# Batched A·Bᵀ: moving load issue to the Scalar queue, all stores to the Sync queue, load gating to GpSimd, with the Scalar loop unrolled

A Trainium2 kernel in Tile, reviewed for correctness before it was run.

## The reference

~~~python
import numpy as np
def setup_inputs():
    batch, m, k, n = 16, 512, 512, 512
    return {
        "a": np.random.randn(batch, m, k).astype(np.float32),
        "b": np.random.randn(batch, n, k).astype(np.float32),
    }
def reference(a: np.ndarray, b: np.ndarray) -> np.ndarray:
    return np.matmul(a, b.transpose(0, 2, 1)).astype(np.float32)
import numpy as _np_drawn
_drawn = setup_inputs
def setup_inputs():
    _np_drawn.random.seed(41569602)
    return _drawn()
~~~

## The kernel before

This version passed the check below.

~~~python
from contextlib import ExitStack
import concourse.bass as bass
import concourse.tile as tile
from concourse import bass_utils, mybir
from concourse._compat import with_exitstack
from concourse.masks import make_identity
@with_exitstack
def kernel_body(
    ctx: ExitStack,
    tc: tile.TileContext,
    a: bass.AP,
    b: bass.AP,
    out: bass.AP,
):
    nc = tc.nc
    P = 128
    batch, M, K = a.shape
    _, N, _ = b.shape
    J = M // P
    KO = K // P
    HP = P // 2
    HK = K // 2
    pairs = batch // 2
    f32 = mybir.dt.float32
    bf16 = mybir.dt.bfloat16
    NL = 7
    NO = 7
    STORES = "SSSSOSOSOSSOOOOOO"
    SW = 5
    LATE = {11: (8, 9), 13: (10, 11), 15: (12, 13)}
    def sbuf(name, shape, dtype):
        return ctx.enter_context(nc.sbuf_tensor(name, shape, dtype))
    def sem(name):
        return tc.alloc_semaphore(name)
    with tc.tile_critical(no_gpsimd_drain=True):
        ident = sbuf("ident", [P, P], bf16)
        one = sbuf("one", [P, 1], f32)
        ld = sbuf("ld", [P, NL, 2 * J, K], f32)
        ha, wa, hb, wb = (
            sbuf(name, [P, 2 * J, HK], bf16) for name in ("ha", "wa", "hb", "wb")
        )
        ta = sbuf("ta", [P, KO, 2 * J * P], bf16)
        tb = sbuf("tb", [P, KO, 2 * J * P], bf16)
        ob = sbuf("ob", [P, NO, J, N], f32)
        tp = ctx.enter_context(nc.psum_tensor("tp", [P, 4, 2 * J, P], bf16))
        ps = ctx.enter_context(nc.psum_tensor("ps", [P, 4, N], f32))
        s_set = sem("s_set")
        s_ld = [sem(f"s_ld{i}") for i in range(NL)]
        s_st = [sem(f"s_st{i}") for i in range(SW)]
        s_go = sem("s_go")
        s_of = sem("s_of")
        s_cd = sem("s_cd")
        s_wa = sem("s_wa")
        s_wb = sem("s_wb")
        s_ca = sem("s_ca")
        s_cb = sem("s_cb")
        s_da = sem("s_da")
        s_ta = sem("s_ta")
        s_tb = sem("s_tb")
        s_ea = sem("s_ea")
        s_eb = sem("s_eb")
        s_mm = sem("s_mm")
        s_pv = sem("s_pv")
        s_out = sem("s_out")
        nc.gpsimd.memset(ident[:], 0.0).then_inc(s_set, 1)
        nc.gpsimd.wait_ge(s_set, 1)
        nc.gpsimd.affine_select(
            out=ident[:], in_=ident[:], compare_op=mybir.AluOpType.not_equal, fill=1.0,
            base=0, pattern=[[-1, P]], channel_multiplier=1,
        ).then_inc(s_set, 1)
        def load(n, engine=nc.sync):
            u, slot = n // 2, n % NL
            src = (a if n % 2 == 0 else b)[2 * u:2 * u + 2].rearrange(
                "e (p j) k -> (e p) j k", j=2 * J
            )
            if n >= NL:
                nc.sync.wait_ge(s_cd, n - NL + 2)
            engine.dma_start(ld[:, slot], src).then_inc(s_ld[slot], 16)
        def landed(n):
            if n < STORES.count("S"):
                return s_st[n % SW], 16 * (n // SW + 1)
            slot = (n - STORES.count("S") + 2) % NL
            return s_ld[slot], 16 * (len(range(slot, 2 * pairs, NL)) + 1 + (n - STORES.count("S") >= NL))
        def store(n):
            engine = nc.gpsimd if n < STORES.count("S") else nc.sync
            engine.wait_ge(s_out, n + 1)
            engine.dma_start(
                out[n].rearrange("(p j) n -> p j n", j=J), ob[:, n % NO]
            ).then_inc(landed(n)[0], 16)
        load(0)
        load(1, nc.scalar)
        for n in range(2, NL):
            load(n)
        for n in range(2 * pairs):
            nc.sync.wait_ge(s_ld[n % NL], 16 * (n // NL + 1)).then_inc(s_go, 1)
            if n > 0 and n + NL - 1 < 2 * pairs:
                load(n + NL - 1)
            for m in LATE.get(n, ()):
                store(m)
        store(batch - 2)
        n_st = n_of = 0
        nc.gpsimd.wait_ge(s_ld[0], 32)
        for what in STORES:
            if what == "S":
                store(n_st)
                n_st += 1
            else:
                nc.gpsimd.wait_ge(*landed(n_of)).then_inc(s_of, 1)
                n_of += 1
        def taker(engine):
            return lambda s, n: engine.wait_ge(s, n).then_inc(s, -n)
        dve = nc.vector.engine
        take = taker(nc.vector)
        nc.vector.nop().then_inc(s_eb, 2)
        nc.vector.nop().then_inc(s_da, 1)
        nc.vector.wait_ge(s_set, 2)
        with nc.Fori(0, pairs, engines=[dve]) as u:
            for x, (h, w, s_c, s_w) in enumerate(
                ((ha, wa, s_ca, s_wa), (hb, wb, s_cb, s_wb))
            ):
                src = ld[:, bass.ds((u * 2 + x) % NL, 1)].rearrange("p o j k -> p (o j) k")
                take(s_go, 1)
                if x == 0:
                    take(s_da, 1)
                nc.vector.tensor_copy(
                    out=h[:, :J, :], in_=src[:, :J, :HK]
                ).then_inc(s_cd, 1)
                nc.vector.tensor_copy(
                    out=h[:, J:, :], in_=src[:, J:, :HK]
                ).then_inc(s_c, 1)
                nc.vector.tensor_copy(out=w[:], in_=src[:, :, HK:]).then_inc(s_w, 1)
            for ko in range(KO):
                if ko == 0:
                    take(s_wa, 1)
                    take(s_da, 1)
                    nc.vector.tensor_copy(out=ha[:], in_=wa[:]).then_inc(s_ca, 1)
                take(s_tb, 1)
                if ko == 1:
                    take(s_wb, 1)
                    nc.vector.tensor_copy(out=hb[:], in_=wb[:]).then_inc(s_cb, 1)
                nc.vector.tensor_copy(
                    out=tb[:, ko, :],
                    in_=tp[:, 2 + ko % 2].rearrange("k j p -> k (j p)"),
                ).then_inc(s_eb, 1)
        act = nc.scalar.engine
        take = taker(nc.scalar)
        nc.scalar.nop().then_inc(s_ea, 2)
        nc.scalar.nop().then_inc(s_of, NO)
        nc.scalar.copy(out=one[:], in_=nc.const_aps.tensor(1.0, (P, 1), f32))
        with nc.Fori(0, pairs, engines=[act]) as u:
            for ko in range(KO):
                if ko < KO - 1:
                    nc.scalar.wait_ge(s_ta, ko + 1)
                else:
                    take(s_ta, KO)
                for e in range(2):
                    c = nc.scalar.copy(
                        out=ta[:, ko, e * J * P:(e + 1) * J * P].rearrange(
                            "k (j p h) -> k j p h", j=J, h=2
                        ),
                        in_=tp[:, ko % 2, :, e * HP:(e + 1) * HP].rearrange(
                            "k (h j) p -> k j p h", h=2
                        ),
                    )
                c.then_inc(s_ea, 1)
            for e in range(2):
                take(s_of, 1)
                dst = ob[:, bass.ds((u * 2 + e) % NO, 1)].rearrange("m o j n -> m (o j) n")
                for j in range(J):
                    if j < J - 1:
                        nc.scalar.wait_ge(s_mm, j + 1)
                    else:
                        take(s_mm, J)
                    c = nc.scalar.copy(
                        out=dst[:, j, :].rearrange("m (p j) -> m p j", j=2 * J),
                        in_=ps[:, j, :].rearrange("m (j p) -> m p j", j=2 * J),
                    )
                    if e == 0:
                        c.then_inc(s_pv, 1)
                    elif j in (0, J - 1):
                        c.then_inc(s_out, 1)
        pe = nc.tensor.engine
        take = taker(nc.tensor)
        with nc.Fori(0, pairs, engines=[pe]):
            with nc.Fori(0, 2, engines=[pe]):
                for x, (h, s_c, s_t, s_e) in enumerate(
                    ((ha, s_ca, s_ta, s_ea), (hb, s_cb, s_tb, s_eb))
                ):
                    take(s_c, 1)
                    for g in range(2):
                        take(s_e, 1)
                        for j in range(2 * J):
                            t = nc.tensor.transpose(
                                tp[:, 2 * x + g, j, :], h[:, j, g * P:(g + 1) * P], ident[:]
                            )
                            if x == 1 and g == 0 and j == 0:
                                t.then_inc(s_da, 1)
                        t.then_inc(s_t, 1)
            for e in range(2):
                for jj in range(0, J, 2):
                    if e == 1:
                        take(s_pv, 2)
                    for kk in range(0, KO, 2):
                        for j in (jj, jj + 1):
                            for ko in (kk, kk + 1):
                                if (e, jj, j) == (0, 0, 0) and ko >= 2:
                                    nc.tensor.wait_ge(s_ea, ko - 1)
                                    nc.tensor.wait_ge(s_eb, ko - 1)
                                t = nc.tensor.matmul(
                                    ps[:, j, :],
                                    ta[:, ko, (e * J + j) * P:(e * J + j + 1) * P],
                                    tb[:, ko, :].rearrange("k (j p) -> k j p", j=2 * J)[
                                        :, :, e * HP:(e + 1) * HP
                                    ],
                                    start=(ko == 0),
                                    stop=(ko == KO - 1),
                                )
                            if kk == KO - 2:
                                t.then_inc(s_mm, 1)
    with tc.tile_critical(sync_engine=act, no_gpsimd_drain=True):
        for n in range(batch - NO, batch - 1):
            nc.scalar.wait_ge(*landed(n))
    waits = nc.cur_bb.bb.instructions[-1]
    last = nc.sync.dma_start(
        out[batch - 1].rearrange("(p j) n -> p j n", j=J), ob[:, (batch - 1) % NO]
    )
    tc.add_manual_dep(
        last.ins,
        waits.name,
        mybir.DependencyInfo(mybir.DependencyClass.NoSync, mybir.DependencyReason.DATA),
        reason="order of issue",
    )
_INS = ['a', 'b']
_OUTS = [((16, 512, 512), 'float32')]
def kernel(**inputs):
    import numpy as _np
    import concourse.bacc as _bacc
    import concourse.tile as _tile
    from concourse import mybir as _mybir
    from concourse.bass_utils import run_bass_kernel_spmd as _run
    nc = _bacc.Bacc("TRN2", target_bir_lowering=False, num_devices=1)
    arrays, args = {}, []
    for name in _INS:
        a = _np.ascontiguousarray(inputs[name])
        if a.dtype.kind in "iu":
            a = a.astype(_np.int64)
        arrays[f"in_{name}_dram"] = a
        args.append(nc.dram_tensor(f"in_{name}_dram", a.shape, _mybir.dt.from_np(a.dtype), kind="ExternalInput").ap())
    for i, (shape, dtype) in enumerate(_OUTS):
        dt = _mybir.dt.from_np(_np.dtype(dtype))
        args.append(nc.dram_tensor(f"out_{i}_dram", shape, dt, kind="ExternalOutput").ap())
    with _tile.TileContext(nc) as tc:
        kernel_body(tc, *args)
    r = _run(nc, [arrays], core_ids=[0])
    got = tuple(r.results[0][f"out_{i}_dram"] for i in range(len(_OUTS)))
    return got[0]
~~~

## The change

The change simplifies the division of work between queues. ScalarE issues almost all loads, those from load 7 on right after it has evacuated a pair's transposed `a`, SP issues stores 0 to 14 in order, and GpSimd only turns landed loads into `s_go`. The ScalarE loop becomes a Python loop with absolute semaphore targets. It can then wait directly for the store that frees an output slot, and `s_of`, `s_cd` and the hand-written store schedule go away.

~~~diff
--- before.py
+++ after.py
@@ -24,11 +24,10 @@
     f32 = mybir.dt.float32
     bf16 = mybir.dt.bfloat16
     NL = 7
     NO = 7
-    STORES = "SSSSOSOSOSSOOOOOO"
+    EARLY = 8
     SW = 5
-    LATE = {11: (8, 9), 13: (10, 11), 15: (12, 13)}
     def sbuf(name, shape, dtype):
         return ctx.enter_context(nc.sbuf_tensor(name, shape, dtype))
     def sem(name):
         return tc.alloc_semaphore(name)
@@ -47,10 +46,8 @@
         s_set = sem("s_set")
         s_ld = [sem(f"s_ld{i}") for i in range(NL)]
         s_st = [sem(f"s_st{i}") for i in range(SW)]
         s_go = sem("s_go")
-        s_of = sem("s_of")
-        s_cd = sem("s_cd")
         s_wa = sem("s_wa")
         s_wb = sem("s_wb")
         s_ca = sem("s_ca")
         s_cb = sem("s_cb")
@@ -67,47 +64,33 @@
         nc.gpsimd.affine_select(
             out=ident[:], in_=ident[:], compare_op=mybir.AluOpType.not_equal, fill=1.0,
             base=0, pattern=[[-1, P]], channel_multiplier=1,
         ).then_inc(s_set, 1)
-        def load(n, engine=nc.sync):
+        def load(n, engine):
             u, slot = n // 2, n % NL
             src = (a if n % 2 == 0 else b)[2 * u:2 * u + 2].rearrange(
                 "e (p j) k -> (e p) j k", j=2 * J
             )
-            if n >= NL:
-                nc.sync.wait_ge(s_cd, n - NL + 2)
             engine.dma_start(ld[:, slot], src).then_inc(s_ld[slot], 16)
         def landed(n):
-            if n < STORES.count("S"):
+            if n < EARLY:
                 return s_st[n % SW], 16 * (n // SW + 1)
-            slot = (n - STORES.count("S") + 2) % NL
-            return s_ld[slot], 16 * (len(range(slot, 2 * pairs, NL)) + 1 + (n - STORES.count("S") >= NL))
+            slot = (n - EARLY + 2) % NL
+            return s_ld[slot], 16 * (len(range(slot, 2 * pairs, NL)) + 1 + (n - EARLY >= NL))
         def store(n):
-            engine = nc.gpsimd if n < STORES.count("S") else nc.sync
-            engine.wait_ge(s_out, n + 1)
-            engine.dma_start(
+            nc.sync.wait_ge(s_out, n + 1)
+            nc.sync.dma_start(
                 out[n].rearrange("(p j) n -> p j n", j=J), ob[:, n % NO]
             ).then_inc(landed(n)[0], 16)
-        load(0)
-        load(1, nc.scalar)
+        load(0, nc.scalar)
+        load(1, nc.sync)
         for n in range(2, NL):
-            load(n)
+            load(n, nc.scalar)
         for n in range(2 * pairs):
-            nc.sync.wait_ge(s_ld[n % NL], 16 * (n // NL + 1)).then_inc(s_go, 1)
-            if n > 0 and n + NL - 1 < 2 * pairs:
-                load(n + NL - 1)
-            for m in LATE.get(n, ()):
-                store(m)
-        store(batch - 2)
-        n_st = n_of = 0
-        nc.gpsimd.wait_ge(s_ld[0], 32)
-        for what in STORES:
-            if what == "S":
-                store(n_st)
-                n_st += 1
-            else:
-                nc.gpsimd.wait_ge(*landed(n_of)).then_inc(s_of, 1)
-                n_of += 1
+            nc.gpsimd.wait_ge(s_ld[n % NL], 16 * (n // NL + 1)).then_inc(s_go, 1)
+        nc.sync.wait_ge(s_ld[0], 32)
+        for n in range(batch - 1):
+            store(n)
         def taker(engine):
             return lambda s, n: engine.wait_ge(s, n).then_inc(s, -n)
         dve = nc.vector.engine
         take = taker(nc.vector)
@@ -121,11 +104,9 @@
                 src = ld[:, bass.ds((u * 2 + x) % NL, 1)].rearrange("p o j k -> p (o j) k")
                 take(s_go, 1)
                 if x == 0:
                     take(s_da, 1)
-                nc.vector.tensor_copy(
-                    out=h[:, :J, :], in_=src[:, :J, :HK]
-                ).then_inc(s_cd, 1)
+                nc.vector.tensor_copy(out=h[:, :J, :], in_=src[:, :J, :HK])
                 nc.vector.tensor_copy(
                     out=h[:, J:, :], in_=src[:, J:, :HK]
                 ).then_inc(s_c, 1)
                 nc.vector.tensor_copy(out=w[:], in_=src[:, :, HK:]).then_inc(s_w, 1)
@@ -142,18 +123,13 @@
                     out=tb[:, ko, :],
                     in_=tp[:, 2 + ko % 2].rearrange("k j p -> k (j p)"),
                 ).then_inc(s_eb, 1)
         act = nc.scalar.engine
-        take = taker(nc.scalar)
         nc.scalar.nop().then_inc(s_ea, 2)
-        nc.scalar.nop().then_inc(s_of, NO)
         nc.scalar.copy(out=one[:], in_=nc.const_aps.tensor(1.0, (P, 1), f32))
-        with nc.Fori(0, pairs, engines=[act]) as u:
+        for u in range(pairs):
             for ko in range(KO):
-                if ko < KO - 1:
-                    nc.scalar.wait_ge(s_ta, ko + 1)
-                else:
-                    take(s_ta, KO)
+                nc.scalar.wait_ge(s_ta, KO * u + ko + 1)
                 for e in range(2):
                     c = nc.scalar.copy(
                         out=ta[:, ko, e * J * P:(e + 1) * J * P].rearrange(
                             "k (j p h) -> k j p h", j=J, h=2
@@ -162,18 +138,19 @@
                             "k (h j) p -> k j p h", h=2
                         ),
                     )
                 c.then_inc(s_ea, 1)
+            for n in (2 * u + NL, 2 * u + NL + 1):
+                if n < 2 * pairs:
+                    load(n, nc.scalar)
             for e in range(2):
-                take(s_of, 1)
-                dst = ob[:, bass.ds((u * 2 + e) % NO, 1)].rearrange("m o j n -> m (o j) n")
+                n = 2 * u + e
+                if n >= NO:
+                    nc.scalar.wait_ge(*landed(n - NO))
                 for j in range(J):
-                    if j < J - 1:
-                        nc.scalar.wait_ge(s_mm, j + 1)
-                    else:
-                        take(s_mm, J)
+                    nc.scalar.wait_ge(s_mm, J * n + j + 1)
                     c = nc.scalar.copy(
-                        out=dst[:, j, :].rearrange("m (p j) -> m p j", j=2 * J),
+                        out=ob[:, n % NO, j, :].rearrange("m (p j) -> m p j", j=2 * J),
                         in_=ps[:, j, :].rearrange("m (j p) -> m p j", j=2 * J),
                     )
                     if e == 0:
                         c.then_inc(s_pv, 1)
~~~

## The check

The check is the build for the chip, then a run in the instruction-level simulator with its race detector on. The run must end, and the outputs must be finite and agree with the reference within bounds. The ways it can end:

A. it passes
B. a data race: two accesses to the same memory (SBUF, PSUM or DRAM) that nothing orders, a PSUM bank conflict among them
C. a semaphore race: a wait that different increments can meet, or an increment or clear that is not ordered with a wait and can change what the wait sees
D. deadlock or hang: instructions wait on each other for ever, whether the build finds the cycle, the simulator stops, or the run times out
E. NaN or inf turns up in an output or on the way
F. wrong values: finite, but they differ from the reference by more than the check allows
G. a read of memory that was never written or still holds another tile's data, or an access out of bounds
H. the build refuses the kernel: no space, an operand or instruction that the hardware rules do not allow, or a check of the builder such as low-precision accumulation
I. the chip stops the program with an error

## The review, before the run

**Riskiest: store completion semaphores `s_st`.** `landed(n)` maps stores 0–7 to `s_st[n % SW]` with `SW = 5`. Stores 0/5, 1/6 and 2/7 therefore share a semaphore, with targets 16 and 32.

- The old GpSimd order `"SSSSOSOSOSSOOOOOO"` waited for `landed(0)` before issuing store 5, `landed(1)` before store 6, and `landed(2)` before store 7.
- Now SP runs `for n in range(batch - 1): store(n)`, and each store waits only for `s_out >= n + 1`.
- Store 5 is issued once `s_out` is 6, at the end of pair 2.
- The only wait for store 0 is ScalarE's `nc.scalar.wait_ge(*landed(n - NO))` at n = 7, which is in pair 3. Nothing before store 5 waits for store 0 to land.
- Both DMAs may thus be in flight on `s_st[0]`, and the wait for 16 can be met by store 5's increments or a mixture. Being on one queue does not help: the Trainium skill's DMA page says completion is not FIFO per issuing engine and asks for one semaphore per transfer in flight.
- If store 5 meets the wait, ScalarE overwrites `ob` slot 0 while store 0 may still be reading it.
- Store 6 (needs `s_out` 7) precedes the n = 8 wait on `s_st[1]`. Store 7 (needs `s_out` 8) precedes the n = 9 wait on `s_st[2]`.
- Output reuse distance is 7 while the semaphore ring holds 5.

**Second: late stores borrowing `s_ld`.** Stores 8–14 use slots 2, 3, 4, 5, 6, 0, 1.

- Store 9 increments `s_ld[3]`, which also carries loads 3 and 10. GpSimd waits there for 32 to learn that load 10 landed.
- Store 9 needs only pair 4, which consumes loads 8 and 9. Load 10 belongs to pair 5, so load 3 plus store 9 could also reach 32.
- Store 11 against load 12 on `s_ld[5]` and store 13 against load 14 on `s_ld[0]` (target 48) have the same shape.
- The removed `LATE = {11: (8, 9), ...}` held these stores behind the relevant load waits on SP. Even stores 8, 10, 12 and 14 are safe, since their own pair consumed the last load of that slot.
- Load 10 is issued in pair 1 and should land long before, but that is timing, not order.

**Load slot reuse.** ScalarE issues loads 2u+7 and 2u+8 after `s_ta >= 4u+4`. The last two `a` transposes need DVE's `ha <- wa` copy, which stands after every cast of both source slots in DVE order. The old `s_cd` scheme relied on the same in-order completion. Safe.

**Load semaphore reuse among loads.** A slot's next load is issued only after its predecessor was waited for and consumed. The targets 16, 32 and 48 are sound apart from the stores above.

**Absolute counts.** PE gives `s_ta` 4 per pair, matched by `KO * u + ko + 1`, ending at 32. It gives `s_mm` 8 per pair in j order, matched by `J * n + j + 1`, ending at 64. ScalarE no longer calls `take`, so the leftover DVE binding is harmless.

**Progress.** SP waits for `s_ld[0] >= 32`; load 7 comes from ScalarE in pair 0, with no dependence on a store. The first ScalarE wait for a store is at n = 7, when store 0 is long issuable. `s_go` gets 16 increments for 16 takes. There is no cycle.

**PSUM, `ta`/`tb`, transposes, matmul groups.** `s_ea`, `s_eb`, `s_pv` and `s_da` keep their counts. Banks, layouts and dtypes are unchanged, so numerics are as before.

**Tail.** `landed(0..8)` are waited for at n = 7..15, and 9..14 in the closing critical section. The last store is unchanged.

**Least trust:** the `landed`/`store` pair now that SP issues without waiting for earlier completions. An ordinary run may well give correct numbers, but a detector that checks which increments can meet a wait should object, first at `s_st[0]`.

Chances: A 13%, B 7%, C 75%, D 2%, E 0%, F 1%, G 1%, H 1%, I 0%.

Forecast: C

## The result

The version failed with a semaphore race.

~~~text
SemaphoreRace: Activation (I-263) waits for semaphore $108 s_st0 >= 16, which can be met by SP (I-87) (incremented it to 16) and also by SP (I-97) (incremented it to 32): on hardware the wait may pass after either.
~~~

## The repair

A later version passed the same check. Against the failing version:

~~~diff
--- before.py
+++ after.py
@@ -25,8 +25,6 @@
     bf16 = mybir.dt.bfloat16
     NL = 7
     NO = 7
-    EARLY = 8
-    SW = 5
     def sbuf(name, shape, dtype):
         return ctx.enter_context(nc.sbuf_tensor(name, shape, dtype))
     def sem(name):
@@ -45,7 +43,7 @@
         ps = ctx.enter_context(nc.psum_tensor("ps", [P, 4, N], f32))
         s_set = sem("s_set")
         s_ld = [sem(f"s_ld{i}") for i in range(NL)]
-        s_st = [sem(f"s_st{i}") for i in range(SW)]
+        s_st = [sem(f"s_st{i}") for i in range(NO)]
         s_go = sem("s_go")
         s_wa = sem("s_wa")
         s_wb = sem("s_wb")
@@ -72,10 +70,7 @@
             )
             engine.dma_start(ld[:, slot], src).then_inc(s_ld[slot], 16)
         def landed(n):
-            if n < EARLY:
-                return s_st[n % SW], 16 * (n // SW + 1)
-            slot = (n - EARLY + 2) % NL
-            return s_ld[slot], 16 * (len(range(slot, 2 * pairs, NL)) + 1 + (n - EARLY >= NL))
+            return s_st[n % NO], 16 * (n // NO + 1)
         def store(n):
             nc.sync.wait_ge(s_out, n + 1)
             nc.sync.dma_start(
~~~

## Which parts matter

Each of these was run through the same check:

- only the part of the repair at lines 48 to 48 (from `s_st = [sem(f"s_st{i}") for i in range(SW)]`) of the failing version: failed with a semaphore race, as before
- only the part of the repair at lines 75 to 78 (from `if n < EARLY:`) of the failing version: was refused by the build ("IndexError: list index out of range /   line 227, in kernel: kernel_body(tc, *args) /   line 89, in kernel_body: store(n)")
- the repair without its part at lines 28 to 29 (from `EARLY = 8`) of the failing version: passed the check

## Why

**The fault.** `landed(n)` sends stores 0 to 7 to `s_st[n % SW], 16 * (n // SW + 1)` with `SW = 5`. Store 0 and store 5 therefore both increment `s_st[0]`, store 0 with target 16 and store 5 with target 32. The changed SP loop issues stores in order, and each waits only for its output:

`nc.sync.wait_ge(s_out, n + 1)`

The order of events is this:

- `s_out` rises by two per pair, at j = 0 and j = J - 1 of e = 1.
- Store 5 needs `s_out >= 6`, which the last copy of pair 2 provides.
- The first wait for store 0 is ScalarE's `nc.scalar.wait_ge(*landed(n - NO))` at n = 7, in pair 3. It is a wait for `s_st[0] >= 16`.

Nothing makes store 0 land before store 5 is issued, so both can be in flight when that wait runs. Either one's 16 increments, or a mixture, can satisfy it.

That is the tool's message. The wait is for `$108 s_st0 >= 16`. The two SP instructions are I-87 and I-97, ten apart, which fits five stores of one wait and one DMA each: stores 0 and 5.

The version before the change reused the same five semaphores safely. GpSimd followed `"SSSSOSOSOSSOOOOOO"`, which put a wait for store 0 ahead of store 5, for store 1 ahead of store 6 and for store 2 ahead of store 7. The change took those waits out of the queue that issues the stores and kept the ring of five.

**The repair.** Two parts work together: `s_st = [sem(f"s_st{i}") for i in range(NO)]` and `return s_st[n % NO], 16 * (n // NO + 1)`. The semaphore ring now has the same length as the output ring `ob[:, n % NO]`.

Store n + 7 is the next to use store n's semaphore, and it needs `s_out >= n + 8`. That increment follows, in ScalarE order, the copies of output n + 7, and those follow the wait for `landed(n)`. Store 7, for example, needs `s_out >= 8`, which comes after the wait for store 0 at n = 7. Two stores on one semaphore can no longer be in flight together. This is a cure, not a silenced check, and it adds no wait.

The runs of parts agree:

- The larger list alone still races, because `landed` still folds by `SW`.
- The new `landed` alone indexes past five semaphores, and the build stops with `IndexError: list index out of range` in `store(n)`.
- Deleting `EARLY = 8` and `SW = 5` is tidying; the repair without that part passes.

**What is not settled.** The tool reported one race. By the code, `s_st[1]` (stores 1 and 6) and `s_st[2]` (stores 2 and 7) have the same shape.

Stores 9, 11 and 13 borrowed `s_ld[3]`, `s_ld[5]` and `s_ld[0]`, with no order against GpSimd's waits for loads 10, 12 and 14. The new `landed` removes that sharing too. No run shows whether it would have failed by itself. A version that fixes only stores 0 to 7 and leaves the borrowing in place is not run.

## On a chip

It could do harm on a chip: ScalarE could pass the wait on store 5's completions and write output 7 into `ob` slot 0 while store 0 still reads it, which would corrupt `out[0]`. The Trainium skill's DMA page says completion is not FIFO per issuing engine, and that a wait can pass early when two DMAs in flight share a semaphore. No chip run is shown, and store 0 has until pair 3 to finish, so how often this would happen is unknown.

## The review in hindsight

The review was right, down to the semaphore. The deciding step was to set two moments side by side: store 5 "is issued once `s_out` is 6, at the end of pair 2", while the only wait for store 0 stands at n = 7, "which is in pair 3". Nothing waits on `s_st[0]` before store 5 is issued.

It also compared the removed `STORES` string with the new loop, which showed which waits had made five semaphores enough. It refused to take the single SP queue as an order of completion. Its line "Output reuse distance is 7 while the semaphore ring holds 5" is in effect the repair.

Its second suspicion, the borrowed `s_ld` semaphores, holds up by the same counting, but no run isolates it.

## What to carry to other kernels

When a hand-written issue order is replaced by a plain loop, list the waits the old order contained and find what now does the work of each. For every DMA semaphore used more than once, check, for each count waited for, that a wait for the transfers in it comes before the issue of the next transfer on that semaphore that the count leaves out; one issuing queue does not give that order. A semaphore ring as long as the buffer ring can give that order without a further wait, where the wait that frees the slot stands ahead of the next transfer from that slot; check that it does.
